# A change to a kernel

A Trainium2 kernel in raw Bass for eight cores. Each change is traced through the code before it is run; then its result is given, and at the end why.

## The inputs

From the reference program:

~~~python
D_MODEL = 1024
BATCH = 8
SEQ = 4096
DEPTH = 1
HEAD_DIM = 64
A_HEADS = D_MODEL // (2 * HEAD_DIM)
A_KV_HEADS = max(1, A_HEADS // 4)
A_WINDOW = 128
B_HEADS = D_MODEL // (2 * HEAD_DIM)
B_PATTERNS = ((128, 1), (512, 4), (2048, 16))
BLOCK = 128
ROPE_THETA = 10000.0
EPS = 1e-6
NEG = -1e30
A_WIDTH = A_HEADS * HEAD_DIM
A_KV_WIDTH = A_KV_HEADS * HEAD_DIM
B_WIDTH = B_HEADS * HEAD_DIM
MIX_WIDTH = A_WIDTH + B_WIDTH
IN_SPLITS = (A_WIDTH, A_KV_WIDTH, A_KV_WIDTH, A_WIDTH, B_WIDTH, B_WIDTH, B_WIDTH, B_WIDTH)
IN_WIDTH = sum(IN_SPLITS)
def setup_inputs(seed: int = 0) -> dict:
    key = jax.random.key(seed)
    ks = jax.random.split(key, 10)
    f32 = jnp.float32
    x = jax.random.normal(ks[0], (BATCH, SEQ, D_MODEL), f32)
    norm_gain = 1.0 + 0.1 * jax.random.normal(ks[1], (DEPTH, D_MODEL), f32)
    w_in = jax.random.normal(ks[2], (DEPTH, D_MODEL, IN_WIDTH), f32) * D_MODEL ** -0.5
    q_norm_a = 1.0 + 0.1 * jax.random.normal(ks[3], (DEPTH, HEAD_DIM), f32)
    k_norm_a = 1.0 + 0.1 * jax.random.normal(ks[4], (DEPTH, HEAD_DIM), f32)
    sinks_a = 0.5 * jax.random.normal(ks[5], (DEPTH, A_HEADS), f32)
    q_norm_b = 1.0 + 0.1 * jax.random.normal(ks[6], (DEPTH, HEAD_DIM), f32)
    k_norm_b = 1.0 + 0.1 * jax.random.normal(ks[7], (DEPTH, HEAD_DIM), f32)
    w_out = jax.random.normal(ks[8], (DEPTH, MIX_WIDTH, D_MODEL), f32) * MIX_WIDTH ** -0.5
    return {"x": x, "norm_gain": norm_gain, "w_in": w_in,
            "q_norm_a": q_norm_a, "k_norm_a": k_norm_a, "sinks_a": sinks_a,
            "q_norm_b": q_norm_b, "k_norm_b": k_norm_b, "w_out": w_out}
~~~

## The kernel

This version passes the check below. Parts that the changes do not touch are left out, as marked.

~~~python
import math
import numpy as np
import ml_dtypes
import concourse.bass as bass
import concourse.mybir as mybir
from collections import namedtuple
from contextlib import ExitStack
from concourse.bass_utils import run_bass_kernel_spmd
F32 = mybir.dt.float32
BF16 = mybir.dt.bfloat16
AF = mybir.ActivationFunctionType
ALU = mybir.AluOpType
S = 4096
D = 1024
E_IN = 3328
NCORES = 8
EPS = 1e-6
TB = 512
NTB = S // TB
NR, NA, NJJ = 4, 4, 32
C_QA, C_KA, C_VA, C_GA, C_QB, C_KB, C_VB, C_GB = 0, 512, 640, 768, 1280, 1792, 2304, 2816
QA, QB, KB = ([(_c + 128 * _i, _g, _k, _t + _i) for _i in range(4)]
              for _c, _g, _k, _t in ((C_QA, 0, "q", 0), (C_QB, 2, "q", 4), (C_KB, 3, "k", 1)))
# ... lines 24 to 44 stand in the diff
    x = dt("x", [S, D], F32, "ExternalInput")
    w_in = dt("w_in", [D, E_IN], F32, "ExternalInput")
    w_out = dt("w_out", [D, D], F32, "ExternalInput")
    gain_b = dt("gain_b", [128, D], F32, "ExternalInput")
    gvec = dt("gvec", [128, 4], F32, "ExternalInput")
    sinks_rep = dt("sinks_rep", [128, 4], F32, "ExternalInput")
    cosT = dt("cosT", [128, S], F32, "ExternalInput")
    sinT = dt("sinT", [128, S], F32, "ExternalInput")
    masks = dt("masks", [NMASK, 128, 2, 512], BF16, "ExternalInput")
    bones = dt("bones", [128, 128], BF16, "ExternalInput")
    rmat = dt("rmat", [128, 128], BF16, "ExternalInput")
    ident = dt("ident", [128, 128], BF16, "ExternalInput")
    out = dt("out", [S, D], F32, "ExternalOutput")
    QTs = dt("QTs", [8, 128, S], BF16, "Internal")
    KTs = dt("KTs", [5, 128, S], BF16, "Internal")
    GTs = dt("GTs", [8, 128, S], BF16, "Internal")
    VAs = dt("VAs", [S, 128], BF16, "Internal")
    VBs = dt("VBs", [S, 4, 128], BF16, "Internal")
    MTs = dt("MTs", [8, 128, S // 2], BF16, "Internal")
    with ExitStack() as ctx:
        sem = lambda n: ctx.enter_context(nc.semaphore(n))
        sems = lambda n, k: [sem(f"{n}{i}") for i in range(k)]
        sb = lambda n, s, d: ctx.enter_context(nc.sbuf_tensor(n, s, d))
# ... lines 68 to 76 left out
        d_wo = sem("d_wo")
        P = project(nc, sem, sems, dict(x=x, w_in=w_in, gain_b=gain_b, gvec=gvec, cosT=cosT, sinT=sinT, bones=bones,
                                        rmat=rmat, ident=ident, QTs=QTs, KTs=KTs, GTs=GTs, VAs=VAs, VBs=VBs), PB)
        A = attend(nc, sem, sems, dict(masks=masks, sinks_rep=sinks_rep, w_out=w_out, QTs=QTs, KTs=KTs, GTs=GTs,
                                       VAs=VAs, VBs=VBs, MTs=MTs), AB, P, d_wo)
        O = output(nc, sem, sems, dict(x=x, MTs=MTs, out=out), OB, A, d_wo)
        def tensor(e):
            P["tensor"](e)
            A["tensor"](e)
            O["tensor"](e)
        def scalar(e):
            P["scalar"](e)
            A["scalar"](e)
            O["scalar"](e)
        def vector(e):
            P["vector"](e)
            A["vector"](e)
            O["vector"](e)
        def gpsimd(e):
            P["gpsimd"](e)
            A["gpsimd"](e)
        def sync(e):
            P["sync"](e, lambda: A["sync"](e, True))
            A["sync"](e, False)
            O["sync"](e)
        with nc.Block() as block:
            block.tensor(tensor)
            block.scalar(scalar)
            block.vector(vector)
# ... lines 106 to 112 stand in the diff
        tr_ps = [c0.enter_context(nc.psum_tensor(f"tr_ps{i}", [128, 8, 128], BF16)) for i in range(4)]
    ps = lambda n, s: c1.enter_context(nc.psum_tensor(n, s, F32))
    return dict(
        w16=sb("w16", [128, 8, E_IN], BF16), gainb=sb("gainb", [128, D], F32), gv=sb("gv", [128, 4], F32),
        bones_sb=sb("bones_sb", [128, 128], BF16), rmat_sb=sb("rmat_sb", [128, 128], BF16),
        ident_sb=sb("ident_sb", [128, 128], BF16),
# ... lines 119 to 125 stand in the diff
        rinv=[sb(f"rinv{i}", [128, TB], F32) for i in range(NCH)], ta=[sb(f"ta{i}", [128, TB], F32) for i in range(NCH)],
        tb=[sb(f"tb{i}", [128, TB], F32) for i in range(NCH)], tc=[sb(f"tc{i}", [128, TB], F32) for i in range(NCH)],
# ... lines 128 to 134 stand in the diff
    w16, gainb, gv, bones_sb, rmat_sb, ident_sb = (B[n] for n in ("w16", "gainb", "gv", "bones_sb", "rmat_sb", "ident_sb"))
    xt, xs16, junk16, ss, rstd, xsT = (B[n] for n in ("xt", "xs16", "junk16", "ss", "rstd", "xsT"))
    cosb, sinb, sq16, qc16, rinv, ta, tb, tc = (B[n] for n in ("cosb", "sinb", "sq16", "qc16", "rinv", "ta", "tb", "tc"))
    o16, kp16, g16, vst, vast = (B[n] for n in ("o16", "kp16", "g16", "vst", "vast"))
    tr_ps, pj_ps, ms_ps, rot_ps = (B[n] for n in ("tr_ps", "pj_ps", "ms_ps", "rot_ps"))
# ... lines 140 to 156 stand in the diff
        if k >= NSO:
            if is_q(k - NSO):
                e.wait_ge(d_o16[k % NSO], 16 * qs_of_slot(k - NSO))
            else:
                e.wait_ge(s_kp, ks_upto(k - NSO))
    def wait_pj_free(e, g):
        if g < NPJ:
# ... lines 164 to 183 stand in the diff
            e.dma_start(out=xt[k % NXT][32 * a:32 * a + 32, :], in_=xv[k // 4][k % 4][a]).then_inc(d_xt[k % NXT], 16)
    def stored(e, n):
        for s in range(NSO):
            e.wait_ge(d_o16[s], 16 * sum(is_q(k) for k in range(s, n * NQK, NSO)))
        for s in range(NKP):
# ... lines 189 to 196 stand in the diff
            wait_pj_free(e, g)
            wait_xsT(e, n)
# ... lines 199 to 205 stand in the diff
            e.wait_ge(s_sq, k + 1)
            if k >= 2:
                e.wait_ge(s_lnv, k - 1)
            e.matmul(ms_ps[k % 2][:], lhsT=bones_sb[:], rhs=sq16[k % NCH][:], start=True, stop=True).then_inc(s_ms, 1)
            e.wait_ge(s_qc, k + 1)
            if k >= 2:
                e.wait_ge(s_tb, k - 1)
            e.matmul(rot_ps[k % 2][:], lhsT=rmat_sb[:], rhs=qc16[k % NCH][:], start=True, stop=True).then_inc(s_rot, 1)
        def project_vb(n, g, j):
            wait_pj_free(e, g)
            if n == 0:
# ... lines 217 to 231 stand in the diff
            e.wait_ge(s_xs16, j + 1)
            for c in range(8):
                i = e.transpose(out=tr_ps[j][:, c, :], in_=xs16[j][:, c * 128:(c + 1) * 128], identity=ident_sb[:])
            i.then_inc(s_tr, 1)
        for g, (n, kind, i) in enumerate(GROUPS):
            if kind == "qk":
                project_fm(n, g, QK[i][0])
            elif kind == "vb":
# ... lines 240 to 249 stand in the diff
            if k >= 1:
                e.wait_ge(s_ss, k)
            e.activation(out=junk16[:], in_=xt[k % NXT][:], func=AF.Square, accum_out=ss[:, k:k + 1]).then_inc(s_ss, 1)
        def rms(k0, k1):
            e.wait_ge(s_ss, k1)
            e.activation(out=rstd[:, k0:k1], in_=ss[:, k0:k1], func=AF.Ln, scale=1.0 / D, bias=EPS).then_inc(s_ln, k1 - k0)
# ... lines 256 to 262 stand in the diff
                e.wait_ge(d_const, 3 * 16)
            if k >= NCH:
                e.wait_ge(s_ms, k - NCH + 1)
            e.activation(out=sq16[cs][:], in_=pj(g)[:], func=AF.Square).then_inc(s_sq, 1)
            if k >= NCH:
                e.wait_ge(s_rot, k - NCH + 1)
# ... lines 269 to 276 stand in the diff
                e.wait_ge(s_o16, k - NCH + 1)
# ... lines 278 to 297 stand in the diff
            load_x_tile(e, k)
        for j in range(4):
            squares(j)
# ... lines 301 to 340 stand in the diff
                e.wait_ge(d_cs[n % 2], 32 * (n // 2 + 1))
            if k >= NCH:
# ... lines 343 to 367 stand in the diff
                e.wait_ge(d_vast, 16 * n)
            e.tensor_copy(out=vast[:], in_=pj(g)[:].rearrange("p (j e) -> p j e", j=4)).then_inc(s_va, 1)
# ... lines 370 to 400 stand in the diff
            cs = k % NCH
            e.wait_ge(s_ta, k + 1)
            e.wait_ge(s_tb, k + 1)
            if k >= NCH:
                e.wait_ge(s_o16, k - NCH + 1)
            e.tensor_tensor(out=tc[cs][:], in0=ta[cs][:], in1=tb[cs][:], op=ALU.add).then_inc(s_tc, 1)
        def to_token_order(k):
            x = ks_upto(k) - 1
            e.wait_ge(s_o16, k + 1)
            if x >= NKP:
                e.wait_ge(d_kp[x % NKP], 16 * (x // NKP))
# ... lines 412 to 425 stand in the diff
        vav = T["VAs"].rearrange("(n j a r) e -> n a j r e", j=NJJ, a=NA, r=NR)
        def load_x(k):
            if k >= NXT:
                e.wait_ge(s_xs16, k - NXT + 1)
# ... lines 430 to 440 stand in the diff
                e.dma_start(out=T["QTs"][QK[i][3]][:, cols], in_=o16[k % NSO][:]).then_inc(d_o16[k % NSO], 16)
            else:
                x = ks_upto(k) - 1
# ... lines 444 to 492 stand in the diff
NMASK = 6
LAG, NP = 3, 6
NWIN, NU = 2, 16
Job = namedtuple("Job", "u w c dil n r half mask col0 group first last")
Group = namedtuple("Group", "u w c kind n r last fin")
def make_jobs():
    jobs, groups = [], []
    for u in range(NU):
        w, c = u // 8, u % 8
        plans = []
        if c >= 4:
            for r in range(NR):
                plans.append(("res", 0, r, [(16, 0, r, h, M_B16, 0) for h in range(2)] if w else [(16, 0, r, 0, M_B16F, 0)]))
        for n in range(4 * w, 4 * w + 4):
            m1 = M_A1 if c < 4 else M_B1
            work = [(1, n, 0, h, m1, 128 if n == 0 and h == 0 else 0) for h in range(2)]
            if c >= 4:
                work += [(4, n, 0, h, M_B4, 0) for h in range(2)] if n else [(4, n, 0, 0, M_B4F, 0)]
            plans.append(("tok", n, 0, work))
        for kind, n, r, work in plans:
            for i, (dil, jn, jr, half, mask, col0) in enumerate(work):
                jobs.append(Job(u, w, c, dil, jn, jr, half, mask, col0, len(groups), i == 0, i == len(work) - 1))
            fin = sum(g.kind == "tok" for g in groups)
            groups.append(Group(u, w, c, kind, n, r, len(jobs) - 1, fin))
    return jobs, groups
JOBS, GROUPS_OUT = make_jobs()
NJ = len(JOBS)
ENDS = {g.last: i for i, g in enumerate(GROUPS_OUT)}
NFIN = sum(g.kind == "tok" for g in GROUPS_OUT)
UEND = [1 + max(k for k, j in enumerate(JOBS) if j.u == u) for u in range(NU)]
FEND = [4 * (u + 1) for u in range(NU)]
def attention_buffers(nc, ctx, E):
    sb = lambda n, s, d: ctx.enter_context(nc.sbuf_tensor(n, s, d))
    W = S // NWIN
    B = dict(E)
    B["Pb"] = [sb(f"Pb{i}", [128, 2, 512], BF16) for i in range(NP)]
    B["tot"] = [sb(f"tot{i}", [128, 2, TB], F32) for i in range(2)]
    B["Rt"] = [sb(f"Rt{i}", [128, TB], F32) for i in range(2)]
    B["M1"] = [sb(f"M1_{i}", [128, TB], F32) for i in range(2)]
    B["Mx"] = [sb(f"Mx{i}", [128, TB], BF16) for i in range(2)]
# ... lines 533 to 546 left out
def attend(nc, sem, sems, T, B, P, d_wo):
# ... lines 548 to 551 left out
    d_c2, d_mb = sem("d_c2"), sem("d_mb")
    d_q, d_k, d_g, d_mx = sems("d_q", 2), sems("d_k", 2), sems("d_g", 2), sems("d_mx", 2)
    d_v1, d_v4, d_v16 = sems("d_v1", 2), sems("d_v4", 2), sems("d_v16", 2)
    s_sink, s_ones = sem("s_sink"), sem("s_ones")
    s_st, s_exp, s_mask, s_pv = sem("s_st"), sem("s_exp"), sem("s_mask"), sem("s_pv")
    s_read = sem("s_read")
    s_ln, s_rec, s_m1, s_mg = sem("s_ln"), sem("s_rec"), sem("s_m1"), sem("s_mg")
# ... lines 559 to 567 left out
    def tensor(e):
        def scores(k):
            J = JOBS[k]
            sl, st = J.u % 2, st_ps[k % 2]
            if k == 0:
                e.wait_ge(P["s_g16"], 8 * NTB)
# ... lines 574 to 580 left out
            def qk(t0, queries, col, width):
                for h in range(2):
                    p = slice(64 * h, 64 * h + 64)
                    i = e.matmul(st[:, h, col:col + width], lhsT=Kc[sl][p, t0:t0 + 127 * J.dil + 1:J.dil],
# ... lines 585 to 587 left out
            if J.dil == 1:
                def run(kb, qb, m, col):
                    return qk(TB * J.n + 128 * kb, lambda t: tokens(t)[:, nq, :, 8 * qb:8 * (qb + m)], col, 128 * m)
# ... lines 591 to 595 left out
            elif J.dil == 4:
                def res(n, r, col):
                    return qk(TB * n + r, lambda t: quarter(t)[:, nq, r, :], col, 128)
# ... lines 599 to 605 left out
            else:
                def res16(w, a, col):
                    return qk(W * w + 4 * a + J.r, lambda t: tokens(t)[:, :, 4 * J.r + a, :], col, 128)
# ... lines 609 to 616 left out
        def values(k):
# ... lines 618 to 627 left out
            if k == 0:
                e.wait_ge(s_ones, 1)
                e.wait_ge(P["s_lnv"], NTB * NQK)
                e.wait_ge(P["s_tb"], NTB * NQK)
                e.wait_ge(P["s_va"], NTB)
            if J.first:
                wait_banks_free(e, J.group)
            def pv(v, col, width, at):
                begin = J.first and col == J.col0
                for t in range(2):
                    for h in range(2):
                        p = slice(64 * h, 64 * h + 64)
                        i = e.matmul(at(ol[p, t, :]), lhsT=ones_sb[:] if t else v[h], rhs=pb[:, h, col:col + width],
                                     start=begin, stop=J.last and col + width == 512, skip_group_check=True)
# ... lines 642 to 647 left out
            if J.dil == 1:
                def run(kb, qb, m, col):
                    tile = heads(V1[sl][:, 4 * (J.n - 4 * J.w) + kb + 1, :])
                    return pv(tile, col, 128 * m,
# ... lines 652 to 657 left out
            elif J.dil == 4:
                def res(n, r, col):
                    tile = heads(V4[sl][:, r, n - 4 * J.w + 1, :])
                    return pv(tile, col, 128, lambda t: t[:, 128 * r:128 * r + 128])
# ... lines 662 to 668 left out
            else:
                def res16(w, a, col):
                    tile = heads(V16[sl][:, 4 * a + J.r, w, :])
                    return pv(tile, col, 128,
# ... lines 673 to 688 left out
    def scalar(e):
# ... lines 690 to 698 left out
        def reciprocal(g):
            G = GROUPS_OUT[g]
# ... lines 701 to 703 left out
            if G.c < 4:
                e.wait_ge(s_pv, G.last + 1)
                e.activation(out=Rt[f % 2][:], in_=ol_ps[g % 2][:, 1, :], func=AF.Ln,
                             bias=sinkb[:, G.c:G.c + 1]).then_inc(s_ln, 1)
# ... lines 708 to 712 left out
        for k in range(NJ + LAG + 3):
# ... lines 714 to 716 left out
            if g is not None and GROUPS_OUT[g].kind == "tok" and GROUPS_OUT[g].c >= 4:
# ... lines 718 to 721 left out
    def vector(e):
# ... lines 723 to 732 left out
        def keep_residues(g):
            G = GROUPS_OUT[g]
# ... lines 735 to 740 left out
        def add_residues(g):
            G = GROUPS_OUT[g]
# ... lines 743 to 747 left out
            e.tensor_tensor(out=tot[f % 2][:], in0=ol_ps[g % 2][:], in1=acc[:, :, TB * nq:TB * nq + TB],
                            op=ALU.add).then_inc(s_read, 1)
        def divide(g):
            G = GROUPS_OUT[g]
# ... lines 752 to 757 left out
        for k in range(NJ + LAG + 4):
            if k < NJ:
                mask(k)
            g = ended(k, 3)
            if g is not None and GROUPS_OUT[g].kind == "tok" and GROUPS_OUT[g].c >= 4:
                divide(g)
            g = ended(k, 1)
            if g is not None and GROUPS_OUT[g].c < 4:
                divide(g)
            g = ended(k, 0)
            if g is not None and GROUPS_OUT[g].kind == "res":
                keep_residues(g)
            elif g is not None and GROUPS_OUT[g].c >= 4:
                add_residues(g)
    def gpsimd(e):
        e.memset(ones_sb[:], 1.0).then_inc(s_ones, 1)
        wo_view = T["w_out"].rearrange("(c p) e -> p c e", p=128)
        for G in GROUPS_OUT:
            if G.kind == "res":
                continue
# ... lines 778 to 784 stand in the diff
            e.wait_ge(d_g[G.u % 2], 16 * (G.u // 2 + 1))
            if G.w == 0:
                if f >= 2:
                    e.wait_ge(d_mx[b], 16 * (f // 2))
                e.tensor_tensor(out=Mx[b][:], in0=M1[b][:], in1=Gc[G.u % 2][:, TB * nq:TB * nq + TB], op=ALU.mult).then_inc(s_mg, 1)
                e.wait_ge(s_mg, f + 1)
                e.dma_start(out=T["MTs"][G.c][:, TB * G.n:TB * G.n + TB], in_=Mx[b][:]).then_inc(d_mx[b], 16)
            else:
                e.tensor_tensor(out=mixw[:, G.c, TB * nq:TB * nq + TB], in0=M1[b][:], in1=Gc[G.u % 2][:, TB * nq:TB * nq + TB],
                                op=ALU.mult).then_inc(s_mg, 1)
        for b in range(2):
            e.wait_ge(d_mx[b], 16 * (NFIN // 4))
    def mixed(e, n):
        f = FEND[8 * (n // 4) + 6] + n % 4
        if n < NTB // 2:
            e.wait_ge(d_mx[f % 2], 16 * (f // 2 + 1))
        else:
# ... lines 802 to 807 left out
    def sync(e, first):
        v_rows = lambda m: T["VBs"][:, m - 1, :] if m else T["VAs"]
        def load_keys_and_queries(u):
# ... lines 811 to 813 left out
            k0 = 0 if w == 0 or c >= 4 else W - TB
            ks = slice(k0, W * (w + 1))
            if c < 4:
                src = T["KTs"][0][64 * (c // 2):64 * (c // 2) + 64, ks]
                e.dma_start(out=Kc[sl][0:64, ks], in_=src).then_inc(d_k[sl], 16)
                e.dma_start(out=Kc[sl][64:128, ks], in_=src).then_inc(d_k[sl], 16)
            else:
                e.dma_start(out=Kc[sl][:, ks], in_=T["KTs"][c - 3][:, ks]).then_inc(d_k[sl], 16)
            e.dma_start(out=Qc[sl][:], in_=T["QTs"][c][:, W * w:W * w + W]).then_inc(d_q[sl], 16)
        def load_values(u):
# ... lines 824 to 831 left out
                    e.dma_start(out=V16[sl][:, r, 0:w + 1, :], in_=keys[r]).then_inc(d_v16[sl], 16)
            e.dma_start(out=V1[sl][:, 17 - n1:, :],
                        in_=v_rows(m)[t1:W * (w + 1), :].rearrange("(b i) e -> i b e", i=128)).then_inc(d_v1[sl], 16)
            if c >= 4:
                t4, n4 = (W - TB, 5) if w else (0, 4)
                keys = v_rows(m)[t4:W * (w + 1), :].rearrange("(b i r) e -> r i b e", i=128, r=4)
                for r in range(4):
                    e.dma_start(out=V4[sl][:, r, 5 - n4:, :], in_=keys[r]).then_inc(d_v4[sl], 16)
        def load_gates(u):
            if u >= 2:
                e.wait_ge(s_mg, FEND[u - 2])
            e.dma_start(out=Gc[u % 2][:], in_=T["GTs"][u % 8][:, W * (u // 8):W * (u // 8) + W]).then_inc(d_g[u % 2], 16)
        if first:
            P["stored"](e, NTB // 2)
            e.dma_start(out=mask_a[:], in_=T["masks"][M_A1]).then_inc(d_c2, 16)
            e.dma_start(out=sinkb[:], in_=T["sinks_rep"]).then_inc(d_c2, 16)
            load_keys_and_queries(0)
# ... lines 849 to 855 stand in the diff
            load_gates(u)
            if u == 1:
                P["stored"](e, NTB)
                e.dma_start(out=mask_b[:], in_=T["masks"][1:].rearrange("m p h f -> p m h f")).then_inc(d_mb, 16)
    return dict(tensor=tensor, scalar=scalar, vector=vector, gpsimd=gpsimd, sync=sync, mixed=mixed, done=done)
def output_buffers(nc, ctx):
    sb = lambda n, s, d: ctx.enter_context(nc.sbuf_tensor(n, s, d))
    return dict(mt=[sb(f"mt{i}", [128, 8, TB], BF16) for i in range(2)],
                x3=[sb(f"x3_{i}", [128, D], F32) for i in range(NX)])
NX = 4
def output(nc, sem, sems, T, B, A, d_wo):
    NT = 4 * NTB
    mt, x3, wo16, mixw = B["mt"], B["x3"], B["wo16"], B["mixw"]
    o3 = [B["acc"][:].rearrange("p t (i d) -> p (t i) d", d=D)[:, i, :] for i in range(4)]
    op_ps = B["st_ps"] + B["ol_ps"]
    d_mt, d_x3, d_o3 = sems("d_mt", 2), sems("d_x3", NX), sems("d_o3", 4)
    s_op, s_o3 = sem("s_op"), sem("s_o3")
    def tensor(e):
        e.wait_ge(d_wo, 8 * 16)
        for k in range(NT):
            n, j, pb = k // 4, k % 4, op_ps[k % 4]
            if n < NTB // 2:
# ... lines 878 to 880 left out
            rows = mt[n % 2][:, :, j * 128:(j + 1) * 128] if n < NTB // 2 else mixw[:, :, (4 * (n - NTB // 2) + j) * 128:][:, :, :128]
# ... lines 882 to 890 left out
    def vector(e):
        for k in range(NT):
# ... lines 893 to 896 left out
            e.tensor_tensor(out=o3[k % 4].rearrange("p (t d) -> p t d", t=2), in0=op_ps[k % 4][:],
                            in1=x3[k % NX][:].rearrange("p (t d) -> p t d", t=2), op=ALU.add).then_inc(s_o3, 1)
    def scalar(e):
        ov = T["out"].rearrange("(n j a r) d -> n r a j d", j=NJJ, a=NA, r=NR)
# ... lines 901 to 906 left out
    def sync(e):
        xv = T["x"].rearrange("(n j a r) d -> n r a j d", j=NJJ, a=NA, r=NR)
        mt_view = T["MTs"].rearrange("c p t -> p c t")
        def load_mt(n):
# ... lines 911 to 913 left out
            e.dma_start(out=mt[n % 2][:], in_=mt_view[:, :, n * TB:(n + 1) * TB]).then_inc(d_mt[n % 2], 16)
        def load_x(k):
            if k >= NX:
                e.wait_ge(s_o3, k - NX + 1)
            for a in range(NA):
                e.dma_start(out=x3[k % NX][32 * a:32 * a + 32, :], in_=xv[k // 4][k % 4][a]).then_inc(d_x3[k % NX], 16)
        load_mt(0)
        for k in range(NX):
            load_x(k)
        for n in range(NTB):
            if n + 1 < NTB // 2:
                load_mt(n + 1)
            for j in range(4):
                k = n * 4 + j
                if k + NX < NT:
                    load_x(k + NX)
    return dict(tensor=tensor, scalar=scalar, vector=vector, sync=sync)
_NC_CACHE = {}
def token_order():
    n, r, a, j = np.meshgrid(np.arange(NTB), np.arange(NR), np.arange(NA), np.arange(NJJ), indexing="ij")
    return (TB * n + 16 * j + 4 * a + r).reshape(-1)
def _consts():
# ... lines 936 to 942 left out
    cosT = np.ascontiguousarray(cos[:, idx].T)
    sinT = np.ascontiguousarray(sin[:, idx].T)
    bf = ml_dtypes.bfloat16
    tok = token_order().reshape(NTB, NR * NA, NJJ)
# ... lines 947 to 972 left out
def kernel(x, norm_gain, w_in, q_norm_a, k_norm_a, sinks_a, q_norm_b, k_norm_b, w_out):
# ... lines 974 to 982 left out
    sinks_rep = np.ascontiguousarray(np.repeat(f32(sinks_a).reshape(4, 2).T, 64, axis=0))
# ... lines 984 to 988 left out
~~~

## The check

Each version is built for the chip and then run in the instruction-level simulator with its race detector on. The run must end, and the outputs must be finite and agree with the reference within bounds. A version can fail by a data race, a semaphore race, a deadlock, NaN or inf, wrong values, a read of memory that it has not written, or a refusal by the build. The simulator fills memory that was never written with NaN and refuses most reads of bytes that still belong to an earlier tile.

## Change 1, to the kernel above

~~~diff
--- before.py
+++ after.py
@@ -24,21 +24,72 @@
 QK = [(C_KA, 1, "k", 0), QA[0], QA[1], KB[0], QA[2], QA[3], KB[1], QB[0], QB[1], KB[2], QB[2], KB[3], QB[3]]
 NQK = len(QK)
 GATE = [C_GA + 128 * i for i in range(4)] + [C_GB + 128 * i for i in range(4)]
-WCOLS = [512, 0, 1792, 256, 1280, 2048, 1536, 2304, 2560, 768, 1024, 2816, 3072]
+WCOLS = [512, 0, 1792, 768, 256, 1280, 1024, 2304, 2560, 2048, 2816, 1536, 3072]
 def wblock(col):
     return next(i for i, a in enumerate(WCOLS) if a <= col < a + 256)
 V_AFTER = {2: 0, 5: 1, 8: 2, 12: 3}
-GROUPS = []
-for _n in range(NTB):
-    for _i in range(NQK):
-        GROUPS.append((_n, "qk", _i))
-        if _n and _i in V_AFTER:
-            GROUPS.append((_n, "vb", V_AFTER[_i]))
-    if _n == 0:
-        GROUPS += [(_n, "vb", _j) for _j in range(4)]
-    GROUPS.append((_n, "va", 0))
-    GROUPS += [(_n, "gate", _i) for _i in range(8)]
-NG = len(GROUPS) // NTB
+def make_groups():
+    groups = []
+    add = lambda n, kind, *which: groups.extend((n, kind, i) for i in which)
+    add(0, "qk", 0, 1, 2)
+    for j in range(4):
+        add(0, "qk", 3 + j)
+        add(1, "turn", j)
+        if j < 2:
+            add(0, "gate", j)
+    add(1, "qk", 0, 1, 2)
+    add(1, "gate", 0, 1)
+    add(1, "qk", 3, 4)
+    add(0, "qk", 7)
+    add(1, "qk", 5, 6)
+    add(0, "qk", 8)
+    add(1, "qk", 7, 8)
+    for n in range(2):
+        add(n, "gate", 2, 3)
+    for i in range(2):
+        add(i, "va", 0)
+        add(0, "vb", 2 * i)
+        add(0, "qk", 9 + i)
+        add(0, "vb", 2 * i + 1)
+        add(1, "qk", 9 + i)
+    for n in range(2):
+        add(n, "gate", 4, 5)
+    for i in range(2):
+        add(1, "vb", 2 * i)
+        add(0, "qk", 11 + i)
+        add(1, "vb", 2 * i + 1)
+        add(1, "qk", 11 + i)
+    for n in range(2):
+        add(n, "gate", 6, 7)
+    for n in range(2, NTB):
+        for i in range(NQK):
+            add(n, "qk", i)
+            if i in V_AFTER:
+                add(n, "vb", V_AFTER[i])
+        add(n, "va", 0)
+        add(n, "gate", *range(8))
+    return groups
+GROUPS = make_groups()
+NG = len(GROUPS)
+of_kind = lambda kind: [(_n, _i) for _n, _kind, _i in GROUPS if _kind == kind]
+CHUNKS, VTILES, GATES = of_kind("qk"), of_kind("vb"), of_kind("gate")
+CHAIN, VTILE, GATED = ({_x: _k for _k, _x in enumerate(_list)} for _list in (CHUNKS, VTILES, GATES))
+TURNED = {_i: _g for _g, (_n, _kind, _i) in enumerate(GROUPS) if _kind == "turn"}
+GEND = [1 + max(_g for _g in range(NG) if GROUPS[_g][0] == _n) for _n in range(NTB)]
+FIRST_CHUNK = [0, 0] + [_n * NQK for _n in range(2, NTB)]
+LAST_CHUNKS = [2 * NQK - 1] + [(_n + 1) * NQK - 1 for _n in range(2, NTB)]
+def chunks_beside(lag):
+    beside, left = [], []
+    for n, kind, i in GROUPS:
+        now = []
+        if kind == "qk":
+            left.append(CHAIN[n, i])
+            now = left[:-lag]
+        elif kind == "gate":
+            now = left
+        left = left[len(now):]
+        beside.append(now)
+    return beside
 def build_nc():
     nc = bass.Bass("TRN2", target_bir_lowering=False)
     dt = lambda name, shape, dtype, kind: nc.dram_tensor(name, shape, dtype, kind=kind).ap()
@@ -106,7 +157,7 @@
             block.gpsimd(gpsimd)
             block.sync(sync)
     return nc
-NXT, NCH, NSO, NSG, NPJ, NKP = 4, 5, 6, 4, 4, 2
+NXT, NXB, NCH, NSO, NSG, NVS, NPJ, NKP = 4, 3, 5, 6, 4, 4, 4, 2
 def projection_buffers(nc, c1):
     sb = lambda n, s, d: c1.enter_context(nc.sbuf_tensor(n, s, d))
     with ExitStack() as c0:
@@ -119,7 +170,7 @@
         xt=[sb(f"xt{i}", [128, D], F32) for i in range(NXT)],
         xs16=[sb(f"xs16_{i}", [128, D], BF16) for i in range(4)],
         junk16=sb("junk16", [128, D], BF16), ss=sb("ss", [128, 32], F32), rstd=sb("rstd", [128, 32], F32),
-        xsT=[sb(f"xsT{i}", [128, 8, TB], BF16) for i in range(2)],
+        xsT=[sb(f"xsT{i}", [128, 8, TB], BF16) for i in range(NXB)],
         cosb=[sb(f"cosb{i}", [128, TB], F32) for i in range(2)], sinb=[sb(f"sinb{i}", [128, TB], F32) for i in range(2)],
         sq16=[sb(f"sq16_{i}", [128, TB], BF16) for i in range(NCH)],
         qc16=[sb(f"qc16_{i}", [128, TB], BF16) for i in range(NCH)],
@@ -128,7 +179,7 @@
         o16=[sb(f"o16_{i}", [128, TB], BF16) for i in range(NSO)],
         kp16=[sb(f"kp16_{i}", [128, TB], BF16) for i in range(NKP)],
         g16=[sb(f"g16_{i}", [128, TB], BF16) for i in range(NSG)],
-        vst=[sb(f"vst{i}", [128, 4, 128], BF16) for i in range(2)], vast=sb("vast", [128, 4, 128], BF16),
+        vst=[sb(f"vst{i}", [128, 4, 128], BF16) for i in range(NVS)], vast=sb("vast", [128, 4, 128], BF16),
         tr_ps=tr_ps, pj_ps=[ps(f"pj_ps{i}", [128, TB]) for i in range(NPJ)],
         ms_ps=[ps(f"ms_ps{i}", [128, TB]) for i in range(2)], rot_ps=[ps(f"rot_ps{i}", [128, TB]) for i in range(2)])
 def project(nc, sem, sems, T, B):
@@ -140,17 +191,16 @@
     d_w, d_ident, d_gain = sems("d_w", len(WCOLS)), sem("d_ident"), sem("d_gain")
     d_xt, d_cs = sems("d_xt", NXT), sems("d_cs", 2)
     d_const = sem("d_const")
-    d_o16, d_kp, d_g16, d_vst = sems("d_o16", NSO), sems("d_kp", NKP), sems("d_g16", NSG), sems("d_vst", 2)
-    d_vast, d_xsT = sem("d_vast"), sems("d_xsT", 2)
+    d_o16, d_kp, d_g16, d_vst = sems("d_o16", NSO), sems("d_kp", NKP), sems("d_g16", NSG), sems("d_vst", NVS)
+    d_vast, d_xsT = sem("d_vast"), sems("d_xsT", NXB)
     s_ss, s_ln, s_rs, s_xs16 = sem("s_ss"), sem("s_lnss"), sem("s_rstd"), sem("s_xs16")
     s_pj, s_ms, s_rot = sem("s_pj"), sem("s_ms"), sem("s_rot")
     s_sq, s_qc, s_lnv, s_rinv = sem("s_sq"), sem("s_qc"), sem("s_lnv"), sem("s_rinv")
     s_ta, s_tb, s_tc, s_o16, s_kp = sem("s_ta"), sem("s_tb"), sem("s_tc"), sem("s_o16"), sem("s_kp")
     s_g16, s_vb, s_va = sem("s_g16"), sem("s_vb"), sem("s_va")
-    s_tr, s_x0 = sem("s_tr"), sem("s_x0")
-    def chain(n, i):
-        return n * NQK + i
-    is_q = lambda k: QK[k % NQK][2] == "q"
+    s_tr, s_x0, s_x1v, s_x1s = sem("s_tr"), sem("s_x0"), sem("s_x1v"), sem("s_x1s")
+    is_q = lambda k: QK[CHUNKS[k][1]][2] == "q"
+    position = lambda n, i: CHAIN[n, i] - FIRST_CHUNK[n]
     qs_of_slot = lambda k: sum(is_q(x) for x in range(k % NSO, k + 1, NSO))
     ks_upto = lambda k: sum(not is_q(x) for x in range(k + 1))
     def wait_o16_free(e, k):
@@ -164,20 +214,27 @@
             return
         n, kind, i = GROUPS[g - NPJ]
         if kind == "qk":
-            e.wait_ge(s_ta, chain(n, i) + 1)
+            e.wait_ge(s_ta, CHAIN[n, i] + 1)
         elif kind == "vb":
-            e.wait_ge(s_vb, n * 4 + i + 1)
+            e.wait_ge(s_vb, VTILE[n, i] + 1)
         elif kind == "va":
             e.wait_ge(s_va, n + 1)
+        elif kind == "turn":
+            e.wait_ge(s_x1s if i % 2 else s_x1v, i // 2 + 1)
         else:
-            e.wait_ge(s_g16, n * 8 + i + 1)
+            e.wait_ge(s_g16, GATED[n, i] + 1)
     def pj(g):
         return pj_ps[g % NPJ]
     def wait_xsT(e, n):
         if n == 0:
             e.wait_ge(s_x0, 4)
+        elif n == 1:
+            e.wait_ge(s_x1v, 2)
+            e.wait_ge(s_x1s, 2)
         else:
-            e.wait_ge(d_xsT[n % 2], 64 * ((n + 1) // 2))
+            wait_turned(e, n)
+    def wait_turned(e, n):
+        e.wait_ge(d_xsT[n % NXB], 64 * len(range(n, 1, -NXB)))
     def load_x_tile(e, k):
         xv = T["x"].rearrange("(n j a r) d -> n r a j d", j=NJJ, a=NA, r=NR)
         for a in range(NA):
@@ -189,8 +246,8 @@
             e.wait_ge(d_kp[s], 16 * len(range(s, ks_upto(n * NQK - 1), NKP)))
         for s in range(NSG):
             e.wait_ge(d_g16[s], 16 * len(range(s, n * 8, NSG)))
-        for s in range(2):
-            e.wait_ge(d_vst[s], 16 * 2 * n)
+        for s in range(NVS):
+            e.wait_ge(d_vst[s], 16 * len(range(s, n * 4, NVS)))
         e.wait_ge(d_vast, 16 * n)
     def tensor(e):
         def project_fm(n, g, col):
@@ -199,7 +256,7 @@
             if n == 0:
                 e.wait_ge(d_w[wblock(col)], 16)
             for dc in range(8):
-                i = e.matmul(pj(g)[:], lhsT=w16[:, dc, col:col + 128], rhs=xsT[n % 2][:, dc, :],
+                i = e.matmul(pj(g)[:], lhsT=w16[:, dc, col:col + 128], rhs=xsT[n % NXB][:, dc, :],
                              start=(dc == 0), stop=(dc == 7))
             i.then_inc(s_pj, 1)
         def norm_and_rotate(k):
@@ -217,15 +274,21 @@
                 e.wait_ge(d_w[wblock(C_VB)], 16)
                 e.wait_ge(d_w[wblock(C_VB + 256)], 16)
             for dc in range(8):
-                i = e.matmul(pj(g)[:], lhsT=xsT[n % 2][:, dc, j * 128:(j + 1) * 128], rhs=w16[:, dc, C_VB:C_VB + 512],
+                i = e.matmul(pj(g)[:], lhsT=xsT[n % NXB][:, dc, j * 128:(j + 1) * 128], rhs=w16[:, dc, C_VB:C_VB + 512],
                              start=(dc == 0), stop=(dc == 7))
             i.then_inc(s_pj, 1)
         def project_va(n, g):
             wait_pj_free(e, g)
             for j in range(4):
                 for dc in range(8):
-                    i = e.matmul(pj(g)[:, 128 * j:128 * j + 128], lhsT=xsT[n % 2][:, dc, j * 128:(j + 1) * 128],
+                    i = e.matmul(pj(g)[:, 128 * j:128 * j + 128], lhsT=xsT[n % NXB][:, dc, j * 128:(j + 1) * 128],
                                  rhs=w16[:, dc, C_VA:C_VA + 128], start=(dc == 0), stop=(dc == 7))
+            i.then_inc(s_pj, 1)
+        def turn_x(g, j):
+            wait_pj_free(e, g)
+            e.wait_ge(s_xs16, 4 + j + 1)
+            for c in range(8):
+                i = e.transpose(out=tr_ps[g % NPJ][:, c, :], in_=xs16[j][:, c * 128:(c + 1) * 128], identity=ident_sb[:])
             i.then_inc(s_pj, 1)
         e.wait_ge(d_ident, 16)
         for j in range(4):
@@ -240,10 +303,12 @@
                 project_vb(n, g, i)
             elif kind == "va":
                 project_va(n, g)
+            elif kind == "turn":
+                turn_x(g, i)
             else:
                 project_fm(n, g, GATE[i])
             if g and GROUPS[g - 1][1] == "qk":
-                norm_and_rotate(chain(n, GROUPS[g - 1][2]))
+                norm_and_rotate(CHAIN[GROUPS[g - 1][0], GROUPS[g - 1][2]])
     def scalar(e):
         def squares(k):
             e.wait_ge(d_xt[k % NXT], 64 * (k // NXT + 1))
@@ -256,7 +321,7 @@
             e.wait_ge(s_ln, k1)
             e.activation(out=rstd[:, k0:k1], in_=rstd[:, k0:k1], func=AF.Exp, scale=-0.5).then_inc(s_rs, k1 - k0)
         def square_and_copy(n, g, i):
-            k = chain(n, i)
+            k = CHAIN[n, i]
             cs = k % NCH
             e.wait_ge(s_pj, g + 1)
             if k == 0:
@@ -269,8 +334,7 @@
             gc = QK[i][1]
             e.activation(out=qc16[cs][:], in_=pj(g)[:], func=AF.Identity,
                          scale=gv[:, gc:gc + 1]).then_inc(s_qc, 1)
-        def inverse_norm(n, i):
-            k = chain(n, i)
+        def inverse_norm(k):
             cs = k % NCH
             e.wait_ge(s_ms, k + 1)
             if k >= NCH:
@@ -278,20 +342,23 @@
             e.activation(out=rinv[cs][:], in_=ms_ps[k % 2][:], func=AF.Ln, bias=EPS).then_inc(s_lnv, 1)
             e.wait_ge(s_lnv, k + 1)
             e.activation(out=rinv[cs][:], in_=rinv[cs][:], func=AF.Exp, scale=-0.5,
-                         bias=(-math.log(8.0) if QK[i][2] == "q" else 0.0)).then_inc(s_rinv, 1)
-        def gate(n, g, gi):
-            s = gi % NSG
+                         bias=(-math.log(8.0) if is_q(k) else 0.0)).then_inc(s_rinv, 1)
+        def gate(g, x):
+            s = x % NSG
             e.wait_ge(s_pj, g + 1)
-            if n * 8 + gi >= NSG:
-                e.wait_ge(d_g16[s], 16 * ((n * 8 + gi) // NSG))
+            if x >= NSG:
+                e.wait_ge(d_g16[s], 16 * (x // NSG))
             e.activation(out=g16[s][:], in_=pj(g)[:], func=AF.Silu).then_inc(s_g16, 1)
-        def store_gate(n, gi):
-            s = gi % NSG
-            e.wait_ge(s_g16, n * 8 + gi + 1)
-            e.dma_start(out=T["GTs"][gi][:, n * TB:(n + 1) * TB], in_=g16[s][:]).then_inc(d_g16[s], 16)
+        def store_gate(x):
+            n, gi = GATES[x]
+            e.wait_ge(s_g16, x + 1)
+            e.dma_start(out=T["GTs"][gi][:, n * TB:(n + 1) * TB], in_=g16[x % NSG][:]).then_inc(d_g16[x % NSG], 16)
         def keep_turned(j):
             e.wait_ge(s_tr, j + 1)
             e.activation(out=xsT[0][:, :, j * 128:(j + 1) * 128], in_=tr_ps[j][:], func=AF.Copy).then_inc(s_x0, 1)
+        def keep_second(g, j):
+            e.wait_ge(s_pj, g + 1)
+            e.activation(out=xsT[1][:, :, j * 128:(j + 1) * 128], in_=tr_ps[g % NPJ][:], func=AF.Copy).then_inc(s_x1s, 1)
         e.dma_start(out=ident_sb[:], in_=T["ident"]).then_inc(d_ident, 16)
         e.dma_start(out=gainb[:], in_=T["gain_b"]).then_inc(d_gain, 16)
         for k in (2, 3):
@@ -301,40 +368,50 @@
             rms(j, j + 1)
         for j in (2, 3):
             keep_turned(j)
+        beside = chunks_beside(2)
         for g, (n, kind, i) in enumerate(GROUPS):
+            if kind == "qk" and i == 0 and 1 < n < NTB - 1:
+                rms(4 * (n + 1), 4 * (n + 2))
+            for k in beside[g]:
+                inverse_norm(k)
             if kind == "qk":
-                if i == (12 if n == 0 else 0) and n + 1 < NTB:
-                    rms(4 * (n + 1), 4 * (n + 2))
-                if i >= 2:
-                    inverse_norm(n, i - 2)
                 square_and_copy(n, g, i)
-                if n == 0 and 8 <= i < 12:
-                    squares(i - 4)
+                p = position(n, i)
+                if n < 2 and 1 <= p < 5:
+                    squares(4 + p - 1)
+                    rms(4 + p - 1, 4 + p)
+                if n < 2 and 16 <= p < 20:
+                    squares(8 + p - 16)
+                if n < 2 and p == 20:
+                    rms(8, 12)
+            elif kind == "turn" and i % 2:
+                keep_second(g, i)
             elif kind == "gate":
-                if i == 0:
-                    inverse_norm(n, NQK - 2)
-                    inverse_norm(n, NQK - 1)
-                gate(n, g, i)
-                if i >= 1:
-                    store_gate(n, i - 1)
-                if i == 7:
-                    store_gate(n, 7)
-                if n + 2 < NTB and i >= 4:
+                x = GATED[n, i]
+                gate(g, x)
+                if x:
+                    store_gate(x - 1)
+                if n < 2 and i >= 6:
+                    squares(12 + 2 * n + i - 6)
+                elif 1 < n < NTB - 2 and i >= 4:
                     squares(4 * (n + 2) + i - 4)
+        store_gate(len(GATES) - 1)
     def vector(e):
         def scale_x(k):
             e.wait_ge(s_rs, k + 1)
             if k >= 4:
                 if k < 8:
                     e.wait_ge(s_tr, k - 3)
+                elif k < 12:
+                    e.wait_ge(s_pj, TURNED[k - 8] + 1)
                 else:
-                    e.wait_ge(d_xsT[(k // 4 - 1) % 2], 64 * (k // 8))
+                    wait_turned(e, k // 4 - 1)
             if k == 0:
                 e.wait_ge(d_gain, 16)
             e.scalar_tensor_tensor(out=xs16[k % 4][:], in0=xt[k % NXT][:], scalar=rstd[:, k:k + 1], in1=gainb[:],
                                    op0=ALU.mult, op1=ALU.mult).then_inc(s_xs16, 1)
         def rotate_cos(n, g, i):
-            k = chain(n, i)
+            k = CHAIN[n, i]
             cs, gc = k % NCH, QK[i][1]
             e.wait_ge(s_qc, k + 1)
             if i == 0:
@@ -343,25 +420,24 @@
                 e.wait_ge(s_tc, k - NCH + 1)
             e.scalar_tensor_tensor(out=ta[cs][:], in0=pj(g)[:], scalar=gv[:, gc:gc + 1], in1=cosb[n % 2][:],
                                    op0=ALU.mult, op1=ALU.mult).then_inc(s_ta, 1)
-        def rotate_sin(n, i):
-            k = chain(n, i)
+        def rotate_sin(k):
+            n = CHUNKS[k][0]
             e.wait_ge(s_rot, k + 1)
             if k >= NCH:
                 e.wait_ge(s_tc, k - NCH + 1)
             e.tensor_tensor(out=tb[k % NCH][:], in0=rot_ps[k % 2][:], in1=sinb[n % 2][:], op=ALU.mult).then_inc(s_tb, 1)
-        def normalise(n, i):
-            k = chain(n, i)
+        def normalise(k):
             e.wait_ge(s_tc, k + 1)
             e.wait_ge(s_rinv, k + 1)
             wait_o16_free(e, k)
             e.tensor_tensor(out=o16[k % NSO][:], in0=tc[k % NCH][:], in1=rinv[k % NCH][:],
                             op=ALU.mult).then_inc(s_o16, 1)
         def copy_vb(n, g, j):
-            k = n * 4 + j
+            k = VTILE[n, j]
             e.wait_ge(s_pj, g + 1)
-            if k >= 2:
-                e.wait_ge(d_vst[k % 2], 16 * (k // 2))
-            e.tensor_copy(out=vst[k % 2][:], in_=pj(g)[:].rearrange("p (m e) -> p m e", m=4)).then_inc(s_vb, 1)
+            if k >= NVS:
+                e.wait_ge(d_vst[k % NVS], 16 * (k // NVS))
+            e.tensor_copy(out=vst[k % NVS][:], in_=pj(g)[:].rearrange("p (m e) -> p m e", m=4)).then_inc(s_vb, 1)
         def copy_va(n, g):
             e.wait_ge(s_pj, g + 1)
             if n >= 1:
@@ -370,31 +446,37 @@
         def keep_turned(j):
             e.wait_ge(s_tr, j + 1)
             e.tensor_copy(out=xsT[0][:, :, j * 128:(j + 1) * 128], in_=tr_ps[j][:]).then_inc(s_x0, 1)
+        def keep_second(g, j):
+            e.wait_ge(s_pj, g + 1)
+            e.tensor_copy(out=xsT[1][:, :, j * 128:(j + 1) * 128], in_=tr_ps[g % NPJ][:]).then_inc(s_x1v, 1)
         scale_x(0)
         scale_x(1)
         keep_turned(0)
         scale_x(2)
         keep_turned(1)
         scale_x(3)
+        beside = chunks_beside(3)
         for g, (n, kind, i) in enumerate(GROUPS):
-            after_chunk = g and GROUPS[g - 1][1] == "qk"
             if kind == "vb":
                 copy_vb(n, g, i)
-                if n == 0:
-                    scale_x(4 + i)
-            if after_chunk:
-                rotate_sin(n, GROUPS[g - 1][2])
+            elif kind == "va":
+                copy_va(n, g)
+            elif kind == "turn" and i % 2 == 0:
+                keep_second(g, i)
+            if g and GROUPS[g - 1][1] == "qk":
+                rotate_sin(CHAIN[GROUPS[g - 1][0], GROUPS[g - 1][2]])
             if kind == "qk":
                 rotate_cos(n, g, i)
-                if i >= 3:
-                    normalise(n, i - 3)
-                if 0 < n < NTB - 1 and i in (1, 3, 5, 7):
+            for k in beside[g]:
+                normalise(k)
+            if kind == "qk":
+                p = position(n, i)
+                if n < 2 and 2 <= p < 6:
+                    scale_x(4 + p - 2)
+                elif n < 2 and 20 <= p < 24:
+                    scale_x(8 + p - 20)
+                elif 1 < n < NTB - 1 and i in (1, 3, 5, 7):
                     scale_x(4 * (n + 1) + i // 2)
-            elif kind == "va":
-                copy_va(n, g)
-            elif kind == "gate" and i == 0:
-                for x in range(NQK - 3, NQK):
-                    normalise(n, x)
     def gpsimd(e):
         w_view = T["w_in"].rearrange("(c p) e -> p c e", p=128)
         def add(k):
@@ -412,14 +494,14 @@
             e.tensor_copy(out=kp16[x % NKP][:].rearrange("p (j a r) -> p r a j", a=NA, r=NR),
                           in_=o16[k % NSO][:].rearrange("p (r a j) -> p r a j", a=NA, r=NR)).then_inc(s_kp, 1)
         for b, c in enumerate(WCOLS):
-            if b == 1:
-                e.wait_ge(d_xt[1], 64)
+            if b < 2:
+                e.wait_ge(d_xt[b], 64)
             e.dma_start(out=w16[:, :, c:c + 256], in_=w_view[:, :, c:c + 256]).then_inc(d_w[b], 16)
         for k in range(NTB * NQK):
             add(k)
-            i = k % NQK
-            for x in range(k - 4, k + 1) if i == NQK - 1 else (k - 4,):
-                if i >= 4 and not is_q(x):
+            p = position(*CHUNKS[k])
+            for x in range(k - 4, k + 1) if k in LAST_CHUNKS else (k - 4,):
+                if p >= 4 and not is_q(x):
                     to_token_order(x)
     def sync(e, load_first_pair):
         vbv = T["VBs"].rearrange("(n j a r) m e -> n r a j m e", j=NJJ, a=NA, r=NR)
@@ -430,11 +512,11 @@
             load_x_tile(e, k)
         def load_tables(n):
             if n >= 2:
-                e.wait_ge(s_tb, (n - 1) * NQK)
+                e.wait_ge(s_tb, CHAIN[n - 2, NQK - 1] + 1)
             e.dma_start(out=cosb[n % 2][:], in_=T["cosT"][:, n * TB:(n + 1) * TB]).then_inc(d_cs[n % 2], 16)
             e.dma_start(out=sinb[n % 2][:], in_=T["sinT"][:, n * TB:(n + 1) * TB]).then_inc(d_cs[n % 2], 16)
-        def store_qk(n, i):
-            k = chain(n, i)
+        def store_qk(k):
+            n, i = CHUNKS[k]
             cols = slice(n * TB, (n + 1) * TB)
             if is_q(k):
                 e.wait_ge(s_o16, k + 1)
@@ -444,49 +526,52 @@
                 e.wait_ge(s_kp, x + 1)
                 e.dma_start(out=T["KTs"][QK[i][3]][:, cols], in_=kp16[x % NKP][:]).then_inc(d_kp[x % NKP], 16)
         def store_vb(n, j):
-            k = n * 4 + j
+            k = VTILE[n, j]
             e.wait_ge(s_vb, k + 1)
-            e.dma_start(out=vbv[n][j], in_=vst[k % 2][:]).then_inc(d_vst[k % 2], 16)
+            e.dma_start(out=vbv[n][j], in_=vst[k % NVS][:]).then_inc(d_vst[k % NVS], 16)
         def store_va(n):
             e.wait_ge(s_va, n + 1)
             e.dma_start(out=vav[n], in_=vast[:]).then_inc(d_vast, 16)
         def turn_x(k):
             n, j = k // 4, k % 4
             e.wait_ge(s_xs16, k + 1)
-            if n >= 2 and j == 0:
-                e.wait_ge(s_pj, (n - 1) * NG)
-            e.dma_start_transpose(out=xsT[n % 2][:, :, j * 128:(j + 1) * 128], in_=xs16[k % 4][:]).then_inc(d_xsT[n % 2], 16)
+            if n >= NXB and j == 0:
+                e.wait_ge(s_pj, GEND[n - NXB])
+            e.dma_start_transpose(out=xsT[n % NXB][:, :, j * 128:(j + 1) * 128], in_=xs16[k % 4][:]).then_inc(d_xsT[n % NXB], 16)
         for k in range(2):
             load_x(k)
         for dst, src in ((gv, "gvec"), (bones_sb, "bones"), (rmat_sb, "rmat")):
             e.dma_start(out=dst[:], in_=T[src]).then_inc(d_const, 16)
+        e.wait_ge(d_xt[1], 64)
         load_tables(0)
-        for n, kind, i in GROUPS:
+        for k in range(4, 8):
+            load_x(k)
+        load_tables(1)
+        beside = chunks_beside(5)
+        for g, (n, kind, i) in enumerate(GROUPS):
+            if kind == "qk" and i == 0 and 1 < n < NTB - 1:
+                load_tables(n + 1)
+            for k in beside[g]:
+                store_qk(k)
             if kind == "qk":
-                if i == (6 if n == 0 else 0) and n + 1 < NTB:
-                    load_tables(n + 1)
-                if i >= 5:
-                    store_qk(n, i - 5)
-                if n == 0 and 3 <= i < 7:
-                    e.wait_ge(d_w[2 + i - 3], 16)
-                    load_x(4 + i - 3)
-                if 0 < n < NTB - 1 and i in (3, 5, 7, 9):
+                p = position(n, i)
+                if n < 2 and 12 <= p < 16:
+                    load_x(8 + p - 12)
+                if n < 2 and 21 <= p < 25:
+                    turn_x(8 + p - 21)
+                    load_x(12 + p - 21)
+                if n == 1 and i == NQK - 1:
+                    load_tables(2)
+                if 1 < n < NTB - 1 and i in (3, 5, 7, 9):
                     turn_x(4 * (n + 1) + (i - 3) // 2)
                     if n + 2 < NTB:
                         load_x(4 * (n + 2) + (i - 3) // 2)
             elif kind == "vb":
                 store_vb(n, i)
-                if n == 0:
-                    turn_x(4 + i)
-                    load_x(8 + i)
             elif kind == "va":
                 store_va(n)
-            elif kind == "gate":
-                if i == 0:
-                    for x in range(NQK - 5, NQK):
-                        store_qk(n, x)
-                    if n == NTB - 2:
-                        load_first_pair()
+            elif kind == "gate" and i == 0 and n == NTB - 2:
+                load_first_pair()
     return dict(tensor=tensor, scalar=scalar, vector=vector, gpsimd=gpsimd, sync=sync, stored=stored,
                 s_pj=s_pj, s_g16=s_g16, s_lnv=s_lnv, s_tb=s_tb, s_va=s_va)
 M_A1, M_B1, M_B4, M_B4F, M_B16, M_B16F = range(6)
@@ -778,7 +863,7 @@
             f, b, nq = G.fin, G.fin % 2, G.n - 4 * G.w
             if f == 8:
                 P["stored"](e, NTB)
-                e.wait_ge(P["s_pj"], NG * NTB)
+                e.wait_ge(P["s_pj"], NG)
             if 8 <= f < 16:
                 e.dma_start(out=wo16[:, f - 8, :], in_=wo_view[:, f - 8, :]).then_inc(d_wo, 16)
             e.wait_ge(s_m1, f + 1)
@@ -849,7 +934,7 @@
             load_values(0)
             load_gates(0)
             return
-        e.wait_ge(P["s_pj"], NG * NTB)
+        e.wait_ge(P["s_pj"], NG)
         for u in range(1, NU):
             load_keys_and_queries(u)
             load_values(u)
~~~

### Trace

1. Inventory, in diff order.
- WCOLS is reordered; `make_groups` interleaves blocks 0 and 1 and adds "turn" groups.
- NG becomes a total; CHAIN, VTILE, GATED, TURNED, GEND, FIRST_CHUNK, LAST_CHUNKS and `chunks_beside` are new.
- NXB=3 (xsT, d_xsT) and NVS=4 (vst, d_vst); s_x1v and s_x1s are new.
- `wait_pj_free` and `wait_xsT` change, `wait_turned` is new; `stored` uses NVS.
- Tensor gains `turn_x` into `tr_ps[g % NPJ]`; scalar and vector gain `keep_second`.
- Squares, rms, scale_x, loads, table loads and stores move; inverse_norm, normalise and store_qk follow `beside`.
- gpsimd waits on d_xt[0] and d_xt[1]; attention waits for s_pj at NG.

2. Group list by hand. g0-2 are chunks k0-2; g3 is k3, g4 turn0, g5 gate; g6 is k4, g7 turn1, g8 gate; g9 is k5, g10 turn2; g11 is k6, g12 turn3. g13-15 are block 1 chunks k7-9, g16-17 gates, g18-25 k10-17, g26-29 gates. g30-39 hold va, vb and k18-21, g40-43 gates, g44-51 vb and k22-25, g52-55 gates. Each later block has 26 groups, so NG = 56 + 6·26 = 212. GEND[0]=54, GEND[1]=56, GEND[2]=82. Every block-1 column first appears in block 0, so `if n == 0: e.wait_ge(d_w...)` covers the later read; VA at 640 lies in block 512, awaited by k0. WCOLS holds all 13 multiples of 256.

3. Is the aliased bank of a turn safe? Turns take banks 0, 3, 2, 0. tr_ps tensors are one bank each (8·128·2 = 2048 bytes), and pj_ps is allocated first after they are released, so index i is the same bank. turn0 waits s_ta≥1, turn1 s_ta≥4, turn2 s_ta≥5, turn3 s_g16≥2. s_ta follows s_qc, so ScalarE's reads have ended too. The next users g8, g11, g14, g16 wait s_x1v≥1, s_x1s≥1, s_x1v≥2, s_x1s≥2, matching one copy per increment on one engine each. PSUM stays separated by these bank-level waits.

4. Are xs16 and xt ready for the turns? Sync issues load_x(4..7) before its loop, waiting s_xs16≥1..4. Scalar runs squares and rms for 4..7 at k1..4; vector scales them at k2..5 after s_tr≥1..4. turn0..3 wait s_xs16≥5..8. Vector reaches scale_x(4) in g2 and scale_x(7) in g9, before turns at g4 and g12 need them. No cycle arises.

5. gpsimd now waits d_xt[0]≥64 with load_x(4) no longer held by d_w. Could another increment meet it? load_x(4) needs s_xs16≥1, which follows load 0's full 64, so only load 0 can bring the value to 64. The same reasoning holds for d_xt[1], and for sync's wait there, which precedes load_x(5).

6. Does a flush at a gate deadlock? At g5 sync must store k0..k3. k3 is a K chunk, so it needs s_kp≥2, after add(7), hence rotate_sin(7) on vector at g14. Before that vector normalises only k0..k4, none of which reuses an o16 slot; loads 4..7 and tables 0 and 1 are already issued. Sync is released.

7. At g16 sync stores 5..9; k7 needs add(11), so vector g20. Vector meanwhile does normalise(7) and (8), freed by stores 1 and 2, and normalise(9), freed by s_kp≥2. normalise(14), at g25, needs store 8, issued after store 7. to_token_order(7) needs d_kp[1]≥16, store of k3, done. squares(8) at k16 needs load_x(8) at sync's k12, reached by then.

8. At g26 store 14 needs add(18), vector g33. Vector's normalise(15..17) needs stores 9 and 11 and s_kp≥5 after add(14); all precede. copy_va(1) at g35 needs store_va(0), after sync leaves g26. At g40 stores 18 and 19 need add(22) and add(23), vector g48. copy_vb for VTILE 4..6 needs stores of tiles 0..2, issued at g31, g33, g36. normalise(19..21) needs store 13, s_kp≥6, store 15: present. This segment also unwinds.

9. The last flush: add(25) triggers to_token_order for 22 and 23; x=8 and 9 wait d_kp≥64, supplied by stores of k18 and k19 at g40. normalise(24) and (25) need s_kp 7 and 8, given after add(22) and add(23). Every K chunk is turned once: k-4 covers 0..21, then 21..25.

10. Tensor against scalar: norm_and_rotate(k) needs s_lnv≥k-1. For k=4 at g7 that is inverse_norm(2), flushed at scalar g5. For k=6 at g12 it is inverse_norm(4), flushed at g8. For k=21 at g40 it is inverse_norm(19), done at g39. Each precedes its need.

11. xsT with three slots: n=2 writes slot 2 fresh. n=3 waits s_pj≥54, the last block-0 reader; n=4 waits 56, n=5 waits 82. `len(range(n, 1, -NXB))` gives 1,1,1,2,2,2 for n=2..7, thus 64 or 128, equal to four transposes each. scale_x(8) waits TURNED; scale_x(12) waits d_xsT[2]≥64. Only sync issues DMA transposes.

12. Tables: load_tables(2) at chunk (1,12) waits s_tb≥25, rotate_sin(24), the last reader of slot 0. It comes after rotate_cos(24) in VectorE's strict FIFO. load_tables(3) waits 26. Both cosb slots are first awaited at i==0.

13. Tile coverage: squares run 4-7, 8-11, 12-15, then 16-31; scale_x, turn and load follow with none missing. Gate stores follow one gate behind and the last is issued after the loop; gate x waits for store x-4. Each count in `stored` is by order of issue, and the first 52 chunks are exactly blocks 0..3.

14. Space grows by 8192 + 2048 bytes. The printed projection buffers come to 186,384 bytes: 53,248 for w16, 24,576 for xsT, 40,960 for rinv, ta, tb and tc, 67,600 for the rest. The Trainium skill gives about 208 KiB usable per partition, leaving about 26,400. The early attention buffers, in lines left out, for unit 0 would need about 22,800 (Kc 8192, Qc 4096, V1 4352, Gc 4096, mask 2048, sink 16). That fits if only slot 0 is early; the total cannot be closed from print.

15. Weighing: no unordered access and no cycle was found. The riskiest new access is the turn writing into a projection bank, closed by `e.wait_ge(s_x1s if i % 2 else s_x1v, i // 2 + 1)` and the s_ta and s_g16 waits. The remaining risks are the space in unprinted lines and a missed wait cycle. The forecast is a pass.

Verdict before the run: it passes the check (chance of passing: 80 in 100).

### Result

The version passed the check. It also gave the right result on a Trainium2 chip.

## Why change 1 passed

A near version deadlocked:

~~~text
DeadlockException: Deadlock detected!
simulate(): machine quiescent with 5 timeline(s) still parked — deadlock:
  Core 0: DVE waits for ACT, ACT waits for SP, SP waits for PL, PL waits for DVE.
  Core 0: DVE is stuck at I-12038 (EventSemaphore, just before kernel.py:419): s_qc (Sem151) is 22 and must be >= 23. ACT I-9440 (Activation, kernel.py:335) would add 1, but comes 7 instructions after I-9433, where ACT is stuck; 81 more instructions would add to it.
[cut]
~~~

From that version to this one:

~~~diff
--- before.py
+++ after.py
@@ -392,5 +392,7 @@
                 if x:
                     store_gate(x - 1)
-                if 1 <= n < NTB - 2 and i >= 4:
+                if n < 2 and i >= 6:
+                    squares(12 + 2 * n + i - 6)
+                elif 1 < n < NTB - 2 and i >= 4:
                     squares(4 * (n + 2) + i - 4)
         store_gate(len(GATES) - 1)
~~~

The code's own waits decide the case: in-order engines must not wait in a ring. The tightest place is sync's flush at g40. It stores k18 to k21 (k17 went at g26); k18 and k19 are K chunks, needing add(22) and add(23), so VectorE up to g48, so ScalarE through g47. load_x(13), (14) and (15) stand on sync after that flush, at k22, k23 and k24; only load_x(12), at k21, stands before it.

ScalarE must therefore not ask for tile 13 before g47. The line `if n < 2 and i >= 6:` with `squares(12 + 2 * n + i - 6)` puts squares 12 to 15 at g52 to g55, behind every chunk of the pair.

The near version's `if 1 <= n < NTB - 2 and i >= 4:` ran squares(13) at gate (1, 5), g43. The message shows the ring: DVE waits for ACT, ACT for SP, SP for PL, PL for DVE, with s_qc at 22 and 23 needed. By the printed waits that is rotate_cos(22) behind squares(13) waiting for load_x(13), sync in store_qk(18), and Pool in add(22). The message does not name these calls.

The trace in hindsight. The outcome was right, but the deciding place was not tested. Steps 6 to 9 follow the store flushes soundly, and step 8 has the g40 flush right, yet "This segment also unwinds" leaves out where ScalarE asks for tiles 12 to 15; step 13 only counts them. One number is false: step 9, "k-4 covers 0..21": k = 4 to 24 give 0..20, and k = 25 takes 21..25 through LAST_CHUNKS; the conclusion holds. Step 14's attention sizes rest on left-out lines. The pass settles its space doubt and the "missed wait cycle" of step 15.

To carry over. When groups of two blocks are interleaved on in-order engines, check for each moved load consumer that its load is issued before any flush that itself needs work placed after that consumer on the consumer's engine.
